# A change to a kernel

A Trainium2 kernel in Tile for eight cores. Each change is traced through the code before it is run; then its result is given, and at the end why.

## The inputs

From the reference program:

~~~python
D_MODEL = 1024
BATCH = 1
SEQ = 512
DEPTH = 1
N_Q_HEADS = 16
N_KV_HEADS = 2
HEAD_DIM = 64
Q_PER_KV = N_Q_HEADS // N_KV_HEADS
WINDOW = 128
BLOCK = 128
ROPE_THETA = 500000.0
ROPE_DIM = HEAD_DIM // 4
ATTN_W = N_Q_HEADS * HEAD_DIM
KV_W = N_KV_HEADS * HEAD_DIM
CONV_CH = D_MODEL
CONV_WIDTH = 31
D_FF = 2816
PLE_DIM = 256
EPS = 1e-6
NEG_INF = -1e30
SPLIT_SIZES = (ATTN_W, KV_W, KV_W, 2 * CONV_CH, 2 * D_MODEL)
D_IN = sum(SPLIT_SIZES)
kernel_name = "hybrid_swa_sink_conformer_conv_macaron_ple"
_drawn_inputs = setup_float32
def setup_float32(seed: int = 0) -> dict:
    key = jax.random.key(0)
    ks = jax.random.split(key, 32)
    def nrm(k, shape, scale):
        return jax.random.normal(k, shape, jnp.float32) * scale
    def gain(k, shape):
        return 1.0 + 0.05 * jax.random.normal(k, shape, jnp.float32)
    L = DEPTH
    return {
        "x": nrm(ks[0], (BATCH, SEQ, D_MODEL), 1.0),
        "p": nrm(ks[1], (DEPTH, BATCH, SEQ, PLE_DIM), 1.0),
        "ffn1_norm": gain(ks[2], (L, D_MODEL)),
        "ffn1_wgu": nrm(ks[3], (L, D_MODEL, 2 * D_FF), D_MODEL ** -0.5),
        "ffn1_wdown": nrm(ks[4], (L, D_FF, D_MODEL), D_FF ** -0.5),
        "mix_norm": gain(ks[5], (L, D_MODEL)),
        "w_in": nrm(ks[6], (L, D_MODEL, D_IN), D_MODEL ** -0.5),
        "q_norm": gain(ks[7], (L, HEAD_DIM)),
        "k_norm": gain(ks[8], (L, HEAD_DIM)),
        "sinks": nrm(ks[9], (L, N_Q_HEADS), 0.5),
        "attn_proj": nrm(ks[10], (L, ATTN_W, D_MODEL), ATTN_W ** -0.5),
        "dw_w": nrm(ks[11], (L, CONV_WIDTH, CONV_CH), CONV_WIDTH ** -0.5),
        "dw_b": nrm(ks[12], (L, CONV_CH), 0.02),
        "conv_ln_g": gain(ks[13], (L, CONV_CH)),
        "conv_ln_b": nrm(ks[14], (L, CONV_CH), 0.02),
        "conv_proj": nrm(ks[15], (L, CONV_CH, D_MODEL), CONV_CH ** -0.5),
        "w_out": nrm(ks[16], (L, D_MODEL, D_MODEL), D_MODEL ** -0.5),
        "ffn2_norm": gain(ks[17], (L, D_MODEL)),
        "ffn2_wgu": nrm(ks[18], (L, D_MODEL, 2 * D_FF), D_MODEL ** -0.5),
        "ffn2_wdown": nrm(ks[19], (L, D_FF, D_MODEL), D_FF ** -0.5),
        "ple_proj": nrm(ks[20], (L, PLE_DIM, D_MODEL), PLE_DIM ** -0.5),
        "ple_norm": gain(ks[21], (L, D_MODEL)),
        "ple_gate_norm": gain(ks[22], (L, D_MODEL)),
        "ple_gate_w": nrm(ks[23], (L, D_MODEL, D_MODEL), D_MODEL ** -0.5),
    }
def setup_float32(seed=0):
    import zlib
    import numpy as np
    out = dict(_drawn_inputs(seed))
    spreads = {}
    factors = {'ffn1_norm': 2.785,
     'mix_norm': 2.999,
     'q_norm': 8.0,
     'k_norm': 8.0,
     'sinks': 59.437,
     'dw_b': 4.876,
     'conv_ln_g': 3.26,
     'conv_ln_b': 8.0,
     'ffn2_norm': 3.318,
     'ple_gate_norm': 53.808,
     'ple_norm': 8.0}
    for name, (base, spread) in spreads.items():
        noise = np.random.default_rng([zlib.crc32(name.encode()), seed]).standard_normal(out[name].shape)
        drawn = base * np.exp(spread * noise) if base else spread * noise
        out[name] = __import__('jax').numpy.asarray(drawn.astype(out[name].dtype))
    for name, factor in factors.items():
        out[name] = (out[name] * factor).astype(out[name].dtype)
    return out
def setup_inputs():
    return {k: jnp.asarray(v).astype(jnp.bfloat16) for k, v in setup_float32(0).items()}
~~~

## The kernel

This version passes the check below. Parts that the changes do not touch are left out, as marked.

~~~python
import ml_dtypes
import numpy as np
import concourse.bass as bass
from concourse import mybir
BF = mybir.dt.bfloat16
F32 = mybir.dt.float32
FH = mybir.dt.float16
I32 = mybir.dt.int32
AF = mybir.ActivationFunctionType
OP = mybir.AluOpType
AX = mybir.AxisListType
NCORE = 8
S = 512
D = 1024
KB = 8
FF = 2816
FS = FF // NCORE
MB = [128, 128, 96]
NCH = 2
CT = S // NCH
TS = CT // NCORE
HT = TS // 2
EPS = 1e-6
NWARM = 10
NPE = (26, 23)
AW = ("core_a", "core_b", "hbm")
def input_shard_spec():
    return {
        "ffn1_wdown": (None, AW, None),
        "ffn2_wdown": (None, AW, None),
        "dw_w": (None, None, AW),
        "dw_b": (None, AW),
        "sinks": (None, AW),
    }
# ... lines 35 to 53 left out
def kernel(tc, ins, outs):
    nc = tc.nc
    out = outs[0]
    V, A, P, T = nc.vector, nc.scalar, nc.gpsimd, nc.tensor
# ... lines 58 to 68 left out
    ):
        def rx(name, shape, dt=FH):
            return [X.tile(shape, dt, name=f"{name}{h}") for h in range(NCH)]
# ... lines 72 to 75 left out
        r2 = [X.tile([128, NCORE, KB * TS], FH, name="r2_0")]
        r2h = [X.tile([128, NCORE, KB * TS // 2], FH, name=f"r2h{i}") for i in range(2)]
# ... lines 78 to 80 left out
        with tc.collective(replica_groups=[list(range(NCORE))], shared_outs=shared, sems=5 * NCH + 11) as cc:
            free_sems = list(cc.sems)
            def exch(dst, src, **kw):
                sem = free_sems.pop(0)
                inc = cc.remote_dma_broadcast_einops(dst[:], src[:], remote_sem=sem, **kw)
                cc.wait_inc(sem, inc, acquire=[dst[:]])
            def a2a(dst, src):
                exch(dst, src, rearrange="R p S f -> S p R f")
            def ag(dst, src):
                exch(dst, src, repeat="R p f -> S p R f")
            cb = W.tile([128, 640], BF, name="cb")
            cs = W.tile([128, 4, 2, 16], F32, name="cs")
            vecs = W.tile([80, 128], BF, name="vecs")
            g3b = W.tile([128, 3, 64], BF, name="g3b")
            snk = W.tile([128, 2], BF, name="snk")
            xw = X.tile([128, KB, D], BF, name="xw")
            xs = xw[:, 0:4, :]
            xnB = xw[:, 4:8, :].rearrange("p a (b s) -> p (a b) s", s=S)
            xnT = xnB.bitcast(FH)
            xo = X.tile([NCH * TS, D], BF, name="xo", tag="xoer")
            pown = X.tile([NCH * TS, 256], BF, name="pown")
            wgu1 = W.tile([128, KB, 2 * FS], BF, name="wgu1")
            wd1 = W.tile([128, 3, D], BF, name="wd1")
            wmx = W.tile([128, KB, 768], BF, name="wmx")
            wap = W.tile([128, KB, D], BF, name="wap")
            wcp = W.tile([128, KB, D], BF, name="wcp")
            wou = W.tile([128, KB, D], BF, name="wou")
            wgu2 = wgu1
            wd2 = wd1
            wpp = W.tile([128, 2, D], BF, name="wpp")
            wgt = xw
            warm = W.tile([128, 1], F32, name="warm")
# ... lines 113 to 115 left out
            v1 = W.tile([8, 128], BF, name="v1")
            A.dma_start(out=v1[:], in_=ins["ffn1_norm"][0, :].rearrange("(k p) -> k p", p=128))
            wz = X.tile([128, 128 + S], FH, name="kT")
            V.memset(wz[:], 0.0)
            def warmup(n):
                wp = PT.tile([128, 256], F32, name="wp", tag="tr")
                for _ in range(n):
                    T.matmul(wp[:], wz[:, 0:128], wz[:, 0:256], start=True, stop=True)
            warmup(NWARM)
            sy = nc.sync
            xr = ins["x"][0].rearrange("(t p) f -> p t f", p=128)
            for t in range(2):
                sy.dma_start(out=xs[:, t, :], in_=xr[:, t, :])
# ... lines 129 to 131 left out
            for nm, n in (("dw_b", 1), ("mix_norm", 8), ("ffn2_norm", 8), ("ple_gate_norm", 8),
                          ("ple_norm", 8), ("conv_ln_g", 8), ("conv_ln_b", 8)):
                P.dma_start(out=vecs[nrow:nrow + n, :], in_=ins[nm][0, :].rearrange("(k p) -> k p", p=128))
                vrow[nm] = nrow
                nrow += n
            vec_rows = nrow
            dww = W.tile([31, 128], BF, name="dww")
            P.dma_start(out=dww[:], in_=ins["dw_w"][0, :, :])
            P.dma_start(out=cb[:, 128:640], in_=cb_d[:, 128:640])
            P.dma_start(out=cs[:].rearrange("p a b c -> p (a b c)"), in_=cs_d[:, :])
            def hold(dma, ins_after):
                if ins_after is not None:
                    tc.add_manual_dep(dma.ins, ins_after.ins.name,
                                      mybir.DependencyInfo(mybir.DependencyClass.Sync, mybir.DependencyReason.DATA),
                                      reason="load after exchange")
            def load_gu(wt, src, after=None):
                v = src[0].rearrange("(k p) f -> p k f", p=128)
                for o in range(2):
                    for half in range(2):
                        hold(sy.dma_start(
                            out=wt[:, 4 * half:4 * half + 4, o * FS:(o + 1) * FS],
                            in_=v[:, 4 * half:4 * half + 4, bass.ds(pid * FS + o * FF, FS)]), after)
            def load_dn(wt, src, after=None):
                hold(sy.dma_start(out=wt[:, 0:2, :], in_=src[0, 0:256, :].rearrange("(i p) f -> p i f", p=128)), after)
                hold(sy.dma_start(out=wt[0:96, 2, :], in_=src[0, 256:352, :]), after)
            def load_sq(wt, src, ks, after=None):
                v = src[0].rearrange("(k p) f -> p k f", p=128)
                for k in ks:
                    hold(sy.dma_start(out=wt[:, k:k + 2, :], in_=v[:, k:k + 2, :]), after)
            load_gu(wgu1, ins["ffn1_wgu"])
            for t in range(2, 4):
                sy.dma_start(out=xs[:, t, :], in_=xr[:, t, :])
            load_dn(wd1, ins["ffn1_wdown"])
            for h in range(NCH):
                sy.dma_start(out=xo[h * TS:(h + 1) * TS, :], in_=ins["x"][0, bass.ds(pid * TS + h * CT, TS), :])
                sy.dma_start(out=pown[h * TS:(h + 1) * TS, :], in_=ins["p"][0, 0, bass.ds(pid * TS + h * CT, TS), :])
            vin = ins["w_in"][0].rearrange("(k p) f -> p k f", p=128)
            pk = pid // 4
            load_sq(wpp, ins["ple_proj"], (0,))
            def load_mx(parts, after=None):
                for c0, src0, n in parts:
                    hold(sy.dma_start(out=wmx[:, :, c0:c0 + n], in_=vin[:, :, bass.ds(src0, n)]), after)
            load_mx([(0, pid * 128, 128), (128, pk * 64 + 1024, 64), (192, pk * 64 + 1152, 64), (256, pid * 128 + 1280, 128)])
            late_mx = [(384, pid * 128 + 2304, 128), (512, pid * 256 + 3328, 256)]
# ... lines 176 to 178 left out
            identh = W.tile([128, 128], FH, name="identh")
            V.tensor_copy(identh[:], ident)
            ones = W.tile([128, 128], BF, name="ones")
            V.memset(ones[:], 1.0 / D)
            rmean = ones
            onef = W.tile([3, 128], BF, name="onef")
            epsf = W.tile([3, 64], BF, name="epsf")
            qT = X.tile([128, 2, 2, 128], FH, name="qT")
            def consts1a():
                for i, nm in enumerate(("q_norm", "q_norm", "k_norm")):
                    P.dma_start(out=g3b[:, i, :], in_=ins[nm][0, :].partition_broadcast(128))
            def consts1b():
                P.dma_start(out=snk[:], in_=ins["sinks"][0, :].partition_broadcast(128))
                P.dma_start(out=epsf[:], in_=eps_d[:, :])
            def consts1c():
                P.memset(onef[:], 1.0)
                P.memset(qT[:], 0.0)
            vt = W.tile([128, vec_rows], F32, name="vt")
            wdv = W.tile([128, 31], BF, name="wdv")
            wdf = W.tile([128, 31], F32, name="wdf")
            diag = W.tile([128, NPE[0], 128], BF, name="diag")
            def consts2():
                vt_p = PT.tile([128, 2, 128], BF, name="vt_p", tag="tr")
                T.transpose(vt_p[:, 0, 0:vec_rows], vecs[0:vec_rows, :], ident[0:vec_rows, 0:vec_rows])
                T.transpose(vt_p[:, 1, 0:31], dww[:], ident[0:31, 0:31])
                V.tensor_copy(vt[:], vt_p[:, 0, 0:vec_rows])
                V.tensor_scalar(wdv[:], vt_p[:, 1, 0:31], 0.5, None, OP.mult)
                V.tensor_copy(wdf[:], wdv[:])
                for j0 in range(0, NPE[0], 8):
                    j1 = min(NPE[0], j0 + 8)
                    P.tensor_tensor(
                        diag[:, j0:j1, :],
                        ident.unsqueeze(1).to_broadcast([128, j1 - j0, 128]),
                        wdv[:, j0:j1].unsqueeze(2).to_broadcast([128, j1 - j0, 128]), OP.mult)
            idf4 = W.tile([128, 128], FH, name="idf4")
            lnb = W.tile([128, 8], FH, name="lnb")
            gq = W.tile([128, 8], F32, name="gq")
            def vec(nm):
                return vt[:, vrow[nm]:vrow[nm] + 8]
            def bc(v, n):
                return v.unsqueeze(2).to_broadcast([128, v.shape[1], n])
            snf = W.tile([128, 2, 2], F32, name="snf")
            nsnf = W.tile([128, 2, 2], F32, name="nsnf")
            g3 = W.tile([128, 3, 64], F32, name="g3")
            def consts3():
                V.tensor_scalar(idf4[:], identh[:], 4.0, None, OP.mult)
                V.tensor_copy(lnb[:], vec("conv_ln_b"))
                V.tensor_scalar(gq[:], vec("ple_gate_norm"), 0.25, None, OP.mult)
                V.tensor_copy(snf[:], snk[:].unsqueeze(2).to_broadcast([128, 2, 2]))
                V.tensor_scalar(nsnf[:], snf[:], -1.0, None, OP.mult)
                V.tensor_scalar(g3[:, 0:2, :], g3b[:, 0:2, :], 0.125, None, OP.mult)
                V.tensor_copy(g3[:, 2, :], g3b[:, 2, :])
            vt1 = W.tile([128, 8], F32, name="vt1")
            def consts0():
                v1p = PT.tile([128, 8], BF, name="v1p", tag="tr")
                T.transpose(v1p[:], v1[:], ident[0:8, 0:8])
                V.tensor_copy(vt1[:], v1p[:])
            ub = X.tile([128, 30 + S], BF, name="ub")
            V.memset(ub[:, 0:30], 0.0)
            vs = X.tile([128, 5, 64], BF, name="vs")
            V.memset(vs[:, 0, :], 0.0)
            kT = wz
            def rsq_ops(ms, n, tag, out=None):
                y = Y.tile([128, n], F32, name="yy", tag="yy" + tag)
                a = Y.tile([128, n], F32, name="aa", tag="aa" + tag)
                t = Y.tile([128, n], F32, name="tt", tag="tt" + tag)
                out = y if out is None else out
                return out, [
                    lambda: V.tensor_scalar(y[:].bitcast(I32), ms.bitcast(I32), -0.5, float(0x5F3759DF), OP.mult, OP.add),
                    lambda: V.tensor_tensor(a[:], y[:], y[:], OP.mult),
                    lambda: V.tensor_tensor(t[:], a[:], ms, OP.mult),
                    lambda: V.tensor_scalar(a[:], t[:], 0.37524651, -1.25158828, OP.mult, OP.add),
                    lambda: V.tensor_tensor(a[:], a[:], t[:], OP.mult),
                    lambda: V.scalar_tensor_tensor(out[:], a[:], 1.87634259, y[:], OP.add, OP.mult)]
            def rsq(ms, n, tag, fill=(), out=None):
                out, ops = rsq_ops(ms, n, tag, out)
                fill = list(fill)
                for i, f in enumerate(ops):
                    f()
                    for g in fill[i:i + 1] if i < 4 else fill[i:] if i == 4 else ():
                        g()
                return out
            def addeps(ss, n, scale, tag):
                ms = Y.tile([128, n], F32, name="ms", tag="ms" + tag)
                V.tensor_scalar(ms[:], ss, scale, EPS, OP.mult, OP.add)
                return ms[:]
            def sumsq(sq, n, tag="sm"):
                pn = (PT if tag == "tr" else PS).tile([128, n], F32, name="pn", tag=tag)
                T.matmul(pn[:], onef[:], epsf[:, 0:n], start=True, stop=False)
                for k in range(KB):
                    T.matmul(pn[:], ones[:], sq[:, k, :], start=False, stop=(k == KB - 1))
                return pn[:]
            class Norm:
                def __init__(self, xT, nm, n):
                    self.xT, self.nm, self.n = xT, nm, n
                def sq(self, xg=None, eng=None, act=True):
                    n = self.n
                    self.q = Y.tile([128, KB, n], BF, name="sq", tag=f"sq{n}", bufs=2 if n == TS else 1)
                    if act == "V":
                        V.tensor_tensor(self.q[:], self.xT, self.xT, OP.mult)
                    elif act:
                        A.activation(self.q[:], self.xT, AF.Square)
                    if xg is None:
                        xg = Y.tile([128, KB, n], F32, name="xg", tag="k2" if n != TS else "k1", bufs=4 if n != TS else 5)
                    self.xg = xg
                    (eng or P).tensor_tensor(xg[:], self.xT, bc(vec(self.nm), n), OP.mult)
                    return self
                def mm(self, tag="sm"):
                    self.pn = sumsq(self.q, self.n, tag)
                    return self
                def rs_ops(self):
                    self.r, ops = rsq_ops(self.pn, self.n, f"r{self.n}")
                    self.rb = self.r[:].unsqueeze(1).to_broadcast([128, KB, self.n])
                    return ops
                def rs(self, fill=()):
                    self.r = rsq(self.pn, self.n, f"r{self.n}", fill)
                    self.rb = self.r[:].unsqueeze(1).to_broadcast([128, KB, self.n])
                    return self
                def out(self, outt):
                    return V.tensor_tensor(outt, self.xg[:], self.rb, OP.mult)
                def send(self, dst):
                    hs = Y.tile([128, KB * TS], FH, name="hs", tag="hs")
                    i = self.out(hs[:].rearrange("p (t k) -> p k t", k=KB))
                    ag(dst, hs)
                    return i
                def send2(self, dsts):
                    for c, dst in enumerate(dsts):
                        hs = Y.tile([128, KB * TS // 2], FH, name="hs", tag=f"hs{c}")
                        V.tensor_tensor(hs[:].rearrange("p (t k) -> p k t", k=4), self.xg[:, 4 * c:4 * c + 4], self.rb[:, 4 * c:4 * c + 4], OP.mult)
                        ag(dst, hs)
            xres = X.tile([128, NCH, KB, TS], F32, name="xres")
            xnd = {}
            def prepS(h):
                ss = Y.tile([128, 4], F32, name="ss", tag="ss")
                V.memset(ss[:, 2:3], 0.0)
                jk = [Y.tile([128, D], BF, name="jk", tag="k2", bufs=4) for _ in range(2)]
                sc = 1.0 / 32.0
                x1 = xs[:, 2 * h + 1, :]
                def second():
                    V.scalar_tensor_tensor(jk[1][:, 0:544], x1[:, 0:544], 1.0 / D, x1[:, 0:544], OP.mult, OP.mult, accum_out=ss[:, 1:2])
                    A.activation(jk[1][:, 544:D], x1[:, 544:D], AF.Square, scale=sc, accum_out=ss[:, 3:4])
                def fin(fill=()):
                    ms = Y.tile([128, 2], F32, name="ms", tag="msp")
                    V.scalar_tensor_tensor(ms[:], ss[:, 0:2], EPS, ss[:, 2:4], OP.add, OP.add)
                    rs = rsq(ms[:], 2, "p", fill)
                    for i in range(2):
                        dg = Y.tile([128, 128], FH, name="dgx", tag="dgx", bufs=2)
                        V.tensor_scalar(dg[:], identh[:], rs[:, i:i + 1], None, OP.mult)
                        xnd[2 * h + i] = dg
                return [lambda: A.activation(jk[0][:], xs[:, 2 * h, :], AF.Square, scale=sc, accum_out=ss[:, 0:1]), second, fin]
            def prepM(t, dg):
                pts = []
                for j in range(2):
                    pt = PM.tile([128, 4, 128], F32, name="pt", tag="mm")
                    for k in range(4):
                        T.matmul(pt[:, k, :], xs[:, t, 512 * j + 128 * k:512 * j + 128 * k + 128], dg, start=True, stop=True)
                    pts.append(pt)
                return pts
            def prepE(t, pts, xt):
                o = xt[:, :, 128 * t:128 * t + 128]
                V.tensor_tensor(o[:, 0:4], pts[0][:], bc(vt1[:, 0:4], 128), OP.mult)
                last = 3 if t % 2 == 0 else 4
                for k in range(last):
                    A.activation(o[:, 4 + k], pts[1][:, k], AF.Copy, scale=vt1[:, 4 + k:5 + k])
                return lambda: V.tensor_scalar(o[:, 7], pts[1][:, 3], vt1[:, 7:8], None, OP.mult)
            def prepR():
                pr = PT.tile([128, 2, 128], F32, name="prb", tag="tr")
                for t in range(2):
                    T.matmul(pr[:, t, :], ones[:], xnd[t][:], start=True, stop=True)
                rb0 = Y.tile([128, CT], F32, name="rb0", tag="k1", bufs=5)
                A.activation(rb0[:], pr[:].rearrange("p t q -> p (t q)"), AF.Copy, scale=float(D))
                xnd["rb"] = rb0
            def prep_own():
                pt = PT.tile([128, KB, NCH * TS], BF, name="pto", tag="tr")
                for k in range(KB):
                    T.transpose(pt[:, k, :], xo[:, 128 * k:128 * k + 128], ident[0:NCH * TS, 0:NCH * TS])
                A.copy(xres[:].rearrange("p h k t -> p k h t"), pt[:].rearrange("p k (h t) -> p k h t", h=NCH))
            ats = {}
            firsts = {}
            def first_of(*key):
                return firsts[key]
            def gu(key, wgu, rhs, i, mid=None, defer=False, mids={}):
                if i == 0:
                    ats[key] = Y.tile([128, 3, CT], FH, name="at", tag="at", bufs=2)
                at, m = ats[key], MB[i]
                pgs = []
                th = Y.tile([128, CT], F32, name="th", tag="th", bufs=3)
                for o in range(2):
                    pgs.append(PM.tile([128, CT], F32, name="pg", tag="mm"))
# ... lines 368 to 383 left out
            class GuRaw:
                def __init__(self, i):
                    key = ("a", 0)
                    if i == 0:
                        ats[key] = Y.tile([128, 3, CT], FH, name="at", tag="at", bufs=2)
                    self.at, self.i, self.m, self.pg = ats[key], i, MB[i], {}
                    self.th = Y.tile([128, CT], F32, name="th", tag="th", bufs=3)
                    self.ap = Y.tile([128, CT], F32, name="ap", tag="k1", bufs=5)
                def mm(self, o):
                    self.pg[o] = PM.tile([128, CT], F32, name="pg", tag="mm")
                    c = o * FS + self.i * 128
                    for k in range(KB):
                        mm = T.matmul(self.pg[o][0:self.m, :], wgu1[:, k, c:c + self.m], xnT[:, k, 0:CT], start=(k == 0), stop=(k == KB - 1))
                        firsts.setdefault(("a", 0), mm)
                def a(self):
                    V.tensor_tensor(self.ap[0:self.m, :], self.pg[0][0:self.m, :], xnd["rb"][0:self.m, :], OP.mult)
                def tanh(self):
                    A.activation(self.th[0:self.m, :], self.ap[0:self.m, :], AF.Tanh, scale=0.5)
                def silu(self):
                    V.scalar_tensor_tensor(self.th[0:self.m, :], self.th[0:self.m, :], 1.0, self.ap[0:self.m, :], OP.add, OP.mult)
                def r(self, eng=P):
                    eng.tensor_tensor(self.th[0:self.m, :], self.th[0:self.m, :], xnd["rb"][0:self.m, :], OP.mult)
                def fin(self):
                    V.tensor_tensor(self.at[0:self.m, self.i, :], self.th[0:self.m, :], self.pg[1][0:self.m, :], OP.mult)
            def parts_of(pds, mm, mid=None):
                (a0, _), (b0, _) = pds[0], pds[1]
                for f in (a0, b0):
                    mm(f, (0, 1))
                if mid is not None:
                    mid()
                for f0, f1 in pds:
                    for f in range(f0, f1):
                        mm(f, (2,) if f in (a0, b0) else (0, 1, 2))
                    yield f0
            def down(key, wd, rcv, mid=None):
                at = ats[key]
                snd = Y.tile([128, NCORE, KB * TS], FH, name="snd", tag="snd", bufs=2)
                sv = snd[:].rearrange("p r (f t) -> p f r t", t=TS)
                pd = {}
                def mm(f, ks):
                    b = f // 2
                    if b not in pd:
                        pd[b] = PM.tile([128, 2, CT], F32, name="pd", tag="mm")
                    for i in ks:
                        T.matmul(pd[b][:, f % 2, :], wd[0:MB[i], i, f * 128:f * 128 + 128], at[0:MB[i], i, :],
                                 start=(i == 0), stop=(i == 2))
                for f in parts_of([(f, f + 2) for f in range(0, KB, 2)], mm, mid):
                    src = pd[f // 2][:].rearrange("p j (r t) -> p j r t", t=TS)
                    if f == KB - 2:
                        V.tensor_copy(sv[:, f, :, :], src[:, 0])
                        last = A.copy(sv[:, f + 1, :, :], src[:, 1])
                    elif f % 4 == 0:
                        V.tensor_copy(sv[:, f:f + 2, :, :], src)
                    else:
                        A.copy(sv[:, f:f + 2, :, :], src)
                a2a(rcv, snd)
                return last
            def down_half(key, wd, rcv, hb):
                at = ats[key]
                snd = Y.tile([128, NCORE, KB * HT], FH, name="sndh", tag="snd", bufs=2)
# ... lines 444 to 446 left out
                def mm(f, ks):
                    f0, f1 = [p for p in pds if p[0] <= f < p[1]][0]
                    if f0 not in pd:
                        pd[f0] = PM.tile([128, f1 - f0, 128], F32, name="pdh", tag="mm")
                    for i in ks:
                        T.matmul(pd[f0][:, f - f0, :], wd[0:MB[i], i, 128 * f:128 * f + 128],
                                 at[0:MB[i], i, :].rearrange("p (r t) -> p r t", t=TS)[:, :, HT * hb:HT * hb + HT],
                                 start=(i == 0), stop=(i == 2))
                def ev(f0, f1, eng):
                    eng(sv[:, f0:f1], pd[f0][:].rearrange("p j (r t) -> p j r t", t=HT))
                for f0 in parts_of(pds, mm):
                    if f0 == 0:
                        ev(0, 4, A.copy)
                def fin():
                    ev(4, 6, V.tensor_copy)
                    ev(6, 8, A.copy)
                    a2a(rcv, snd)
                return fin
            def folds(rcv, h, eng=V):
                t1 = Y.tile([128, 4, KB * TS], FH, name="t1", tag="k2", bufs=4)
                t2 = Y.tile([128, 2, KB * TS], FH, name="t2", tag="k1", bufs=5)
                t3 = Y.tile([128, KB * TS], F32, name="t3", tag="k1", bufs=5)
                xv = xres[:, h].rearrange("p k t -> p (k t)")
                return [lambda: eng.tensor_tensor(t1[:], rcv[:, 0:4, :], rcv[:, 4:8, :], OP.add),
                        lambda: V.tensor_tensor(t2[:], t1[:, 0:2, :], t1[:, 2:4, :], OP.add),
                        lambda: V.tensor_tensor(t3[:], t2[:, 0, :], t2[:, 1, :], OP.add),
                        lambda: V.scalar_tensor_tensor(xv, t3[:], 0.25, xv, OP.mult, OP.add)]
            def fold(rcv, h):
                return [f() for f in folds(rcv, h)][0]
            def tail_fold(h):
                d = st[h]
                nrm = d["fn"] = Norm(None, "ple_gate_norm", TS)
                nrm.q = Y.tile([128, KB, TS], BF, name="sq", tag=f"sq{TS}", bufs=2)
                nrm.xg = Y.tile([128, KB, TS], BF, name="xgf", tag="xgf")
                parts = [(0, 0, KB), (1, 0, 4), (1, 4, KB)]
                pfs = []
                for hb, k0, k1 in parts:
                    pf = (PM if hb else PS).tile([128, k1 - k0, HT], F32, name="pf", tag="mm" if hb else "pc")
# ... lines 485 to 498 left out
                xh = d["xh"] = Y.tile([128, KB, TS], FH, name="xh", tag="sT")
                yield [lambda pf=pf, hb=hb, k0=k0, k1=k1: V.tensor_scalar(xh[:, k0:k1, HT * hb:HT * hb + HT], pf[:], 0.25, None, OP.mult)
                       for pf, (hb, k0, k1) in zip(pfs, parts)]
            def agv(g):
                return g[:].rearrange("p r (t k) -> p k (r t)", k=KB)
            st = [dict() for _ in range(NCH)]
            def mixA0(h):
                gv = agv(g1[h])
                ms_ = Y.tile([128, NCORE, 4 * TS], BF, name="msn", tag="k2", bufs=4)
                st[h].update(gv=gv, ms=ms_, mv=ms_[:].rearrange("p r (s t) -> p s r t", t=TS))
                pq = PM.tile([128, 2, CT], F32, name="pq", tag="mm")
                for t in range(2):
                    for k in range(KB):
                        mm_ = T.matmul(pq[:, t, :], gv[:, k, 128 * t:128 * t + 128], wmx[:, k, 0:256],
                                 start=(k == 0), stop=(k == KB - 1))
                        mm = mm_ if t == 0 and k == 0 else mm
                st[h]["pq"] = pq
                return mm
            def mixA1(h):
                pq = st[h]["pq"]
                sq = Y.tile([128, 2, 192], F32, name="sqq", tag="sqq")
                A.activation(sq[:], pq[:, :, 0:192], AF.Square)
                A.copy(vs[:, 1 + 2 * h:3 + 2 * h, :], pq[:, :, 192:256])
                ss = Y.tile([128, 6], F32, name="ssq", tag="ssq")
                zn = Y.tile([128, 2, 3, 64], F32, name="zn", tag="zn")
                st[h].update(zn=zn, ss=ss)
                return [lambda: V.tensor_reduce(ss[:].rearrange("p (a b) -> p a b", a=2), sq[:].rearrange("p a (b d) -> p a b d", d=64), AX.X, OP.add),
                        lambda: V.tensor_tensor(zn[:].rearrange("p a b d -> p a (b d)"), pq[:, :, 0:192],
                                                g3[:].rearrange("p b d -> p (b d)").unsqueeze(1).to_broadcast([128, 2, 192]), OP.mult)]
            def mixR(h):
                ms = addeps(st[h]["ss"][:], 6, 1.0 / 64, "q")
                st[h]["rs"], ops = rsq_ops(ms, 6, "q")
                return ops
            def mixB(h):
                zn, rs = st[h]["zn"], st[h]["rs"]
                zf = zn[:].rearrange("p a b d -> p (a b) d")
                qk = Y.tile([128, 2, 3, 64], FH, name="qk", tag="k1", bufs=5)
                qf = qk[:].rearrange("p a b d -> p (a b) d")
                zr = Y.tile([128, 2, 3, 16], F32, name="zr", tag="zr")
                ra = Y.tile([128, 2, 3, 16], F32, name="ra", tag="ra")
                rb = Y.tile([128, 2, 3, 16], F32, name="rb", tag="rb")
                cst = cs[:, 2 * h:2 * h + 2]
                def f_add():
                    V.tensor_tensor(qk[:, :, :, 0:16], ra[:], rb[:], OP.add)
                def f_rb(a_, b_):
                    V.tensor_tensor(rb[:, :, :, a_:a_ + 8], zr[:, :, :, b_:b_ + 8],
                                    cst[:, :, 1, a_:a_ + 8].unsqueeze(2).to_broadcast([128, 2, 3, 8]), OP.mult)
# ... lines 546 to 552 left out
            def mixU(h, o):
                gv = st[h]["gv"]
                if o == 0:
                    st[h]["pu"] = PM.tile([128, 2, CT], F32, name="pu", tag="mm")
                pu = st[h]["pu"]
                for k in range(KB):
                    mm = T.matmul(pu[:, o, :], wmx[:, k, 256 + 128 * o:384 + 128 * o], gv[:, k, :], start=(k == 0), stop=(k == KB - 1))
                return mm
            def mixU1(h):
                pu = st[h]["pu"]
                th = Y.tile([128, CT], F32, name="thu", tag="th", bufs=3)
                A.activation(th[:], pu[:, 1, :], AF.Tanh, scale=0.5)
                return lambda: V.scalar_tensor_tensor(ub[:, 30 + CT * h:30 + CT * h + CT], th[:], 1.0, pu[:, 0, :], OP.add, OP.mult)
            def mixG(h, o):
                gv, mv = st[h]["gv"], st[h]["mv"]
                pg = PM.tile([128, CT], F32, name="pgt", tag="mm")
                for k in range(KB):
                    T.matmul(pg[:], wmx[:, k, 512 + 128 * o:640 + 128 * o], gv[:, k, :], start=(k == 0), stop=(k == KB - 1))
                return lambda: A.activation(mv[:, 2 + o, :, :], pg[:].rearrange("p (r t) -> p r t", t=TS), AF.Tanh, scale=0.5)
            def mixT(h):
                qk = st[h]["qk"]
                pt = PT.tile([128, 4, 128], FH, name="pqk", tag="tr")
                for t in range(2):
                    T.transpose(pt[:, t, :], qk[:, t, 0:2, :].rearrange("p a d -> p (a d)"), identh[:])
                    for i in range(2):
                        T.transpose(pt[64 * i:64 * i + 64, 2 + t, :], qk[:, t, 2, :], identh[:], tile_position=(0, 64 * i))
                c0 = 128 + CT * h
                A.copy(kT[:, c0:c0 + CT].rearrange("p (t q) -> p t q", t=2), pt[:, 2:4, :])
                A.copy(qT[0:64, 0], pt[0:64, 0:2, :])
                return lambda: V.tensor_copy(qT[64:128, 1], pt[64:128, 0:2, :])
            def mixS(h, mid=None):
                mx = Y.tile([128, 2, 2], F32, name="mx", tag="mx")
                nm = Y.tile([128, 2, 2], F32, name="nm", tag="nm")
                es = Y.tile([128, 2, 2], F32, name="es", tag="es")
                ls = Y.tile([128, 2, 2], F32, name="ls", tag="ls")
                pr = Y.tile([128, 4, 256], BF, name="pr", tag="k2", bufs=4)
                pss = []
                for hd in range(2):
                    if hd and mid is not None:
                        mid()
                    ps = PM.tile([128, 2, 256], F32, name="ps", tag="mm")
# ... lines 594 to 598 left out
                def soft(hd):
                    def f_exp():
                        V.scalar_tensor_tensor(nm[:, hd, :], mx[:, hd, :], -1.0, nsnf[:, hd, :], OP.mult, OP.min)
                        for n in range(2):
                            A.activation(pr[:, 2 * hd + n, :], pss[hd][:, n, :], AF.Exp, bias=nm[:, hd, n:n + 1], accum_out=ls[:, hd, n:n + 1])
                    def f_es():
                        V.tensor_tensor(es[:, hd, :], snf[:, hd, :], nm[:, hd, :], OP.add)
                        A.activation(es[:, hd, :], es[:, hd, :], AF.Exp)
                    return [lambda: V.tensor_reduce(mx[:, hd, :], pss[hd][:], AX.X, OP.max), f_exp, f_es]
                st[h].update(ls=ls, es=es, pr=pr)
                return soft
            def conv(h, j0, j1=None):
# ... lines 611 to 613 left out
                if j0 == 0:
                    st[h]["pc"] = PS.tile([128, CT], F32, name="pc", tag="pc", bufs=1)
# ... lines 616 to 622 left out
            def convP(h, n, act=False):
                d = st[h]
                j = d.setdefault("cj", NPE[h])
                if j == NPE[h]:
                    d["cva"] = Y.tile([128, CT], F32, name="cva", tag="cva")
                    d["cvl"] = Y.tile([128, CT], FH, name="cvl", tag="cvl")
                for j in range(j, min(j + n, 31)):
                    src = ub[:, CT * h + j:CT * h + j + CT]
                    cvt = d["cva"] if j == NPE[h] else Y.tile([128, CT], FH, name="cvt", tag="cvt", bufs=2)
# ... lines 632 to 638 left out
            def mixP1(h, hd):
                d = st[h]
                ls, es = d["ls"], d["es"]
                if hd == 0:
                    d["rd"] = Y.tile([128, 2, 2], F32, name="rd", tag="rd")
                    d["dg"] = Y.tile([128, 4, 128], FH, name="dg", tag="k1", bufs=5)
                rd, dg = d["rd"], d["dg"]
                def f_dg(n):
                    V.tensor_scalar(dg[:, 2 * hd + n, :], identh[:], rd[:, hd, n:n + 1], None, OP.mult)
                return [lambda: V.tensor_tensor(ls[:, hd, :], ls[:, hd, :], es[:, hd, :], OP.add),
                        lambda: V.reciprocal(rd[:, hd, :], ls[:, hd, :]),
                        lambda: f_dg(0), lambda: f_dg(1)]
            def mixP2a(h, hd):
                d = st[h]
                pr, dg = d["pr"], d["dg"]
                if hd == 0:
                    d["pT"] = Y.tile([128, 8, 128], BF, name="pT", tag="k2", bufs=4)
                pp = d["pp", hd] = PM.tile([128, 4, 128], F32, name="pp", tag="mm")
                for i in range(2):
                    for b in range(2):
                        T.matmul(pp[:, 2 * i + b, :], pr[:, 2 * hd + i, 128 * b:128 * b + 128], dg[:, 2 * hd + i, :], start=True, stop=True)
            def mixP2b(h, hd):
                o, pp = st[h]["pT"][:, 4 * hd:4 * hd + 4, :], st[h]["pp", hd]
                if hd == 0 or h == 1:
                    A.copy(o, pp[:])
                else:
                    A.copy(o[:, 0:2], pp[:, 0:2, :])
                    V.tensor_copy(o[:, 2:4], pp[:, 2:4, :])
            def mixP3a(h, eng, mid=None):
                pT, mv, ms_ = st[h]["pT"], st[h]["mv"], st[h]["ms"]
                po = PT.tile([128, CT], F32, name="po", tag="tr")
                for hd in range(2):
                    if hd and mid is not None:
                        mid()
                    for n in range(2):
                        for b in range(2):
                            T.matmul(po[64 * hd:64 * hd + 64, 128 * n:128 * n + 128], vs[:, 2 * h + n + b, :],
                                     pT[:, 2 * (2 * hd + n) + b, :], start=(b == 0), stop=(b == 1))
                return lambda: eng(mv[:, 0, :, :], po[:].rearrange("p (r t) -> p r t", t=TS))
            def mixP3b(h):
                a2a(mr[h], st[h]["ms"])
            def sqmm(ps, w, rhs, fs=range(KB)):
                for f in fs:
                    for k in range(KB):
                        T.matmul(ps[:, f, :], w[:, k, 128 * f:128 * f + 128], rhs(k), start=(k == 0), stop=(k == KB - 1))
            def g4(ap):
                return ap.rearrange("p (r o) t -> p r o t", o=2)
            def postA(h):
                d = st[h]
                m = d["m"] = mr[h][:].rearrange("p r (s t) -> p r s t", t=TS)
                pn = PS.tile([128, TS], F32, name="pmu", tag="sm")
                for k in range(KB):
                    mm = T.matmul(pn[:], rmean[:], m[:, k, 1, :], start=(k == 0), stop=(k == KB - 1))
                mu = Y.tile([128, TS], FH, name="mu", tag="mu")
                yc = Y.tile([128, KB, TS], FH, name="yc", tag="k1", bufs=5)
                sq = Y.tile([128, KB, TS], BF, name="sqy", tag="sqy")
                yg = Y.tile([128, KB, TS], FH, name="yg", tag="k1", bufs=5)
                d.update(sq=sq, yg=yg)
                def f2():
                    V.tensor_tensor(yc[:], m[:, :, 1, :], mu[:].unsqueeze(1).to_broadcast([128, KB, TS]), OP.subtract)
                    A.activation(sq[:], yc[:], AF.Square)
                    P.tensor_tensor(yg[:], yc[:], bc(vec("conv_ln_g"), TS), OP.mult)
                return mm, [lambda: V.tensor_copy(mu[:], pn[:]), f2]
            def postB(h):
                d = st[h]
                d["pa"] = PM.tile([128, KB, TS], F32, name="pa", tag="mm")
                sqmm(d["pa"], wap, lambda k: d["m"][:, k, 0, :], range(6))
                postM(h)
                sqmm(d["pa"], wap, lambda k: d["m"][:, k, 0, :], range(6, KB))
                m1 = d["m1"] = Y.tile([128, KB, TS], BF, name="m1", tag="m1")
                return lambda: V.scalar_tensor_tensor(g4(m1[:]), d["m"][:, 0:4, 2:4, :], 1.0, g4(d["pa"][:]), OP.add, OP.mult)
            def postM(h):
                st[h]["pv"] = sumsq(st[h]["sq"], TS)
            def postV(h, fill=(), tail=None):
                d = st[h]
                yg = d["yg"]
                rs = rsq(d["pv"], TS, f"r{TS}", fill, Y.tile([128, TS], FH, name="rsv", tag="rsv"))
                V.tensor_tensor(yg[:], yg[:], rs[:].unsqueeze(1).to_broadcast([128, KB, TS]), OP.mult)
                V.tensor_tensor(yg[:], yg[:], bc(lnb[:], TS), OP.add)
                th = Y.tile([128, KB, TS], F32, name="thy", tag="k1", bufs=5)
                A.activation(th[:], yg[:], AF.Tanh, scale=0.5)
                if tail is not None:
                    tail()
                sT = d["sT"] = Y.tile([128, KB, TS], BF, name="sT", tag="sT")
                V.scalar_tensor_tensor(sT[:], th[:], 1.0, yg[:], OP.add, OP.mult)
            def postC(h):
                d = st[h]
                pcv = PM.tile([128, KB, TS], F32, name="pcv", tag="mm")
                sqmm(pcv, wcp, lambda k: d["sT"][:, k, :])
                m2 = Y.tile([128, KB, TS], F32, name="m2", tag="k1", bufs=5)
                V.scalar_tensor_tensor(g4(m2[:]), d["m"][:, 4:8, 2:4, :], 1.0, g4(pcv[:]), OP.add, OP.mult)
                mg = d["mg"] = Y.tile([128, KB, TS], BF, name="mg", tag="mg")
                V.scalar_tensor_tensor(mg[:], m2[:], 0.5, d["m1"][:], OP.mult, OP.add)
            def postX(h):
                px = PM.tile([128, KB, TS], F32, name="px", tag="mm")
                sqmm(px, wou, lambda k: st[h]["mg"][:, k, :])
                return lambda: V.scalar_tensor_tensor(xres[:, h], px[:], 0.5, xres[:, h], OP.mult, OP.add)
            eT = X.tile([128, KB, NCH * TS], F32, name="eT")
            pl = {}
            def ple1():
                n = NCH * TS
                pt = PT.tile([128, 2, n], BF, name="ptp", tag="tr")
                for k in range(2):
                    T.transpose(pt[:, k, :], pown[:, 128 * k:128 * k + 128], ident[0:n, 0:n])
                pl["t"] = Y.tile([128, 2, n], BF, name="pTt", tag="pTt")
                V.tensor_copy(pl["t"][:], pt[:])
            def ple2():
                n = NCH * TS
                pe = PM.tile([128, KB, n], F32, name="pe", tag="mm")
                for f in range(KB):
                    for k in range(2):
                        T.matmul(pe[:, f, :], wpp[:, k, 128 * f:128 * f + 128], pl["t"][:, k, :], start=(k == 0), stop=(k == 1))
                er = pl["er"] = X.tile([128, KB, n], F32, name="er", tag="xoer")
                A.copy(er[:], pe[:])
                pl["n"] = Norm(er[:], "ple_norm", n)
            def ple3():
                n = pl["n"].rs()
                V.scalar_tensor_tensor(eT[:], n.xg[:], 0.5, n.rb, OP.mult, OP.mult)
            def finS(h, eng):
                d = st[h]
                xgf = Y.tile([128, KB, TS], BF, name="xgf", tag="xgf")
                d["fn"] = Norm(xres[:, h], "ple_gate_norm", TS).sq(xgf, eng)
            def finM(h):
                d = st[h]
                d["pgg"] = []
                for c in range(2):
                    pg = PM.tile([128, 4, TS], F32, name="pgg", tag="mm")
                    for f in range(4):
                        for k in range(KB):
                            T.matmul(pg[:, f, :], wgt[:, k, 512 * c + 128 * f:512 * c + 128 * f + 128], d["fn"].xg[:, k, :],
                                     start=(k == 0), stop=(k == KB - 1))
                    d["pgg"].append(pg)
            def finB(h, c):
                d = st[h]
                rb = d["fn"].r[:].unsqueeze(1).to_broadcast([128, 4, TS])
                zf = Y.tile([128, 4, TS], F32, name="zgf", tag="zgf", bufs=2)
                z = Y.tile([128, 4, TS], FH, name="zg", tag="zg", bufs=2)
                V.tensor_tensor(zf[:], d["pgg"][c][:], rb, OP.mult)
                yield
                A.activation(zf[:], zf[:], AF.Tanh, scale=0.5)
                yield
                V.scalar_tensor_tensor(z[:], zf[:], 1.0, eT[:, 4 * c:4 * c + 4, TS * h:TS * h + TS], OP.add, OP.mult)
                d["ot", c] = z
            def finC(h, c):
                d = st[h]
                ot, xh, p0 = d["ot", c], d["xh"], 64 * c
                pt = PT.tile([128, 2, 128], F32, name="ptf", tag="tr")
                for k in range(4):
                    q = p0 + TS * (k // 2)
                    T.matmul(pt[q:q + TS, k % 2, :], xh[:, 4 * c + k, :], identh[:], start=True, stop=False, tile_position=(0, q))
                    T.matmul(pt[q:q + TS, k % 2, :], ot[:, k, :], identh[:], start=False, stop=True, tile_position=(0, q))
                fs = Y.tile([128, 256], BF, name="fs", tag="fs", bufs=2)
                d["fs", c] = fs
                eng = A.copy if c == 0 else V.tensor_copy
                return lambda: eng(fs[p0:p0 + 64, :], pt[p0:p0 + 64, :, :].rearrange("p a b -> p (a b)"))
            def finE(h, a, b):
                ag(frt[h][a:b, :, :], st[h]["fs", a // 64][a:b, :])
            def finD(h, a, eng):
                col = 8 * a
                eng.dma_start(out=out[0, CT * h:CT * h + CT, col:col + 256].rearrange("(r t) f -> t r f", t=TS),
                              in_=frt[h][a:a + TS, :, :])
            def xn(h):
                return lambda k: xnT[:, k, CT * h:CT * h + CT]
            ET = mybir.EngineType
            with tc.manual_schedule():
                gu1 = lambda h, i, **kw: gu(("a", h), wgu1, xn(h), i, **kw)
                nop = lambda: None
                run = lambda fs: [f() for f in fs]
                s0 = prepS(0)
                s0[0]()
                m0 = prepM(0, ident)
                consts0()
                m1 = prepM(1, ident)
                warmup(14)
                f = prepE(0, m0, xnT)
                s0[1]()
                prepE(1, m1, xnT)
                f()
                s0[2]()
                consts1a()
                consts1b()
                u0, u1, u2 = [GuRaw(i) for i in range(3)]
                u0.mm(0)
                u1.mm(0)
                prepR()
                s1 = prepS(1)
                s1[0]()
                u0.mm(1)
                u0.a()
                u1.mm(1)
                u1.a()
                u0.tanh()
                s1[1]()
                u1.tanh()
                u2.mm(0)
                def f_c():
                    u1.silu()
                    u1.r()
                def f_b():
                    u0.silu()
                    u0.r()
                s1[2]([nop, f_b, nop, f_c])
                u2.mm(1)
                u2.a()
                u2.tanh()
                u0.fin()
                consts1c()
                u1.fin()
                m2 = prepM(2, xnd[2][:])
                u2.silu()
                u2.r(V)
                f = prepE(2, m2, xnT)
                u2.fin()
                m3 = prepM(3, xnd[3][:])
                consts2()
                prepE(3, m3, xnT)
                f()
                i = down(("a", 0), wd1, r1[0], mid=prep_own)
                load_mx(late_mx, i)
                load_sq(wap, ins["attn_proj"], (0,), i)
                consts3()
                gu1(1, 0)
# ... lines 861 to 867 left out
                d = gu1(1, 2, mid=n0.mm, defer=True)
                n0.rs([nop, d[0], nop, nop, d[1]])
                i = n0.send(g1[0])
                load_sq(wap, ins["attn_proj"], (2,), i)
                i = down(("a", 1), wd1, r1[1])
                load_sq(wap, ins["attn_proj"], (4, 6), i)
                load_sq(wcp, ins["conv_proj"], (0, 2, 4, 6), i)
                fl = folds(r1[1], 1, P)
                ple2()
# ... lines 877 to 879 left out
                ssq, zn = mixA1(0)
                u1 = mixU1(0)
                fl[0]()
                ssq()
                R = mixR(0)
# ... lines 885 to 889 left out
                fb[1]()
                u1()
                run(fb[2:])
                run(fl[1:3])
# ... lines 894 to 903 left out
                sf = mixS(0, n1.mm)
                s0, s1, r = sf(0), sf(1), n1.rs_ops()
                s0[0]()
                s0[1]()
                r[0]()
                s0[2]()
                s1[0]()
                r[1]()
                s1[1]()
                r[2]()
                s1[2]()
                r[3]()
                p = mixP1(0, 0)
# ... lines 917 to 930 left out
                i = mixP3a(0, V.tensor_copy)()
                load_sq(wou, ins["w_out"], (0, 2, 4, 6), i)
                load_gu(wgu1, ins["ffn2_wgu"], i)
                load_dn(wd1, ins["ffn2_wdown"], i)
                mixP3b(0)
                mixA0(1)
# ... lines 937 to 941 left out
                R = mixR(1)
# ... lines 943 to 948 left out
                postV(0, [R[2], R[3], R[4], R[5], lambda: (fb[0](), fb[1]())], lambda: run(fb[2:]))
                u1 = mixU1(1)
                tg()
                tq = mixT(1)
                u1()
                tq()
                m1()
# ... lines 956 to 983 left out
                g2v = [[g[h][:].rearrange("p r (t k) -> p k (r t)", k=4) for g in g2] for h in range(NCH)]
                gu2 = lambda h, i, **kw: gu(("b", h), wgu1, lambda k: g2v[h][k // 4][:, k % 4, :], i, **kw)
                d = gu2(0, 0, defer=True)
                d[0]()
# ... lines 988 to 1009 left out
                xh = st[0]["xh"] = Y.tile([128, KB, TS], FH, name="xh", tag="m1")
                P.tensor_copy(xh[:], xres[:, 0])
                st[1]["xr"] = Y.tile([128, KB, TS], FH, name="xr", tag="mg")
# ... lines 1013 to 1056 left out
~~~

## The check

Each version is built for the chip and then run in the instruction-level simulator with its race detector on. The run must end, and the outputs must be finite and agree with the reference within bounds. A version can fail by a data race, a semaphore race, a deadlock, NaN or inf, wrong values, a read of memory that it has not written, or a refusal by the build. The simulator fills memory that was never written with NaN and refuses most reads of bytes that still belong to an earlier tile. Tile gives a tile its slot at its first write; tiles of one tag take their slots in the order in which the code first writes them, while other ready work may be reordered; a deadlock over slots is found when the kernel is built.

## Change 1, to the kernel above

~~~diff
--- before.py
+++ after.py
@@ -144,9 +144,9 @@
                     tc.add_manual_dep(dma.ins, ins_after.ins.name,
                                       mybir.DependencyInfo(mybir.DependencyClass.Sync, mybir.DependencyReason.DATA),
                                       reason="load after exchange")
-            def load_gu(wt, src, after=None):
+            def load_gu(wt, src, after=None, os=(0, 1)):
                 v = src[0].rearrange("(k p) f -> p k f", p=128)
-                for o in range(2):
+                for o in os:
                     for half in range(2):
                         hold(sy.dma_start(
                             out=wt[:, 4 * half:4 * half + 4, o * FS:(o + 1) * FS],
@@ -158,9 +158,10 @@
                 v = src[0].rearrange("(k p) f -> p k f", p=128)
                 for k in ks:
                     hold(sy.dma_start(out=wt[:, k:k + 2, :], in_=v[:, k:k + 2, :]), after)
-            load_gu(wgu1, ins["ffn1_wgu"])
+            load_gu(wgu1, ins["ffn1_wgu"], os=(0,))
             for t in range(2, 4):
                 sy.dma_start(out=xs[:, t, :], in_=xr[:, t, :])
+            load_gu(wgu1, ins["ffn1_wgu"], os=(1,))
             load_dn(wd1, ins["ffn1_wdown"])
             for h in range(NCH):
                 sy.dma_start(out=xo[h * TS:(h + 1) * TS, :], in_=ins["x"][0, bass.ds(pid * TS + h * CT, TS), :])
@@ -309,7 +310,7 @@
             xres = X.tile([128, NCH, KB, TS], F32, name="xres")
             xnd = {}
             def prepS(h):
-                ss = Y.tile([128, 4], F32, name="ss", tag="ss")
+                ss = Y.tile([128, 4], F32, name="ss", tag="ss", bufs=2)
                 V.memset(ss[:, 2:3], 0.0)
                 jk = [Y.tile([128, D], BF, name="jk", tag="k2", bufs=4) for _ in range(2)]
                 sc = 1.0 / 32.0
@@ -814,44 +815,47 @@
                 s0[1]()
                 prepE(1, m1, xnT)
                 f()
+                s1 = prepS(1)
+                s1[0]()
                 s0[2]()
                 consts1a()
                 consts1b()
+                s1[1]()
                 u0, u1, u2 = [GuRaw(i) for i in range(3)]
                 u0.mm(0)
                 u1.mm(0)
                 prepR()
-                s1 = prepS(1)
-                s1[0]()
+                u2.mm(0)
                 u0.mm(1)
-                u0.a()
-                u1.mm(1)
-                u1.a()
-                u0.tanh()
-                s1[1]()
-                u1.tanh()
-                u2.mm(0)
-                def f_c():
-                    u1.silu()
-                    u1.r()
-                def f_b():
+                def f0():
+                    u0.a()
+                    u0.tanh()
+                def f1():
+                    u1.a()
+                    u1.tanh()
+                def f2():
+                    u2.a()
+                    u2.tanh()
+                def f3():
                     u0.silu()
                     u0.r()
-                s1[2]([nop, f_b, nop, f_c])
+                s1[2]([f0, f1, f2, nop, f3])
+                u1.mm(1)
+                u1.silu()
+                u1.r()
                 u2.mm(1)
-                u2.a()
-                u2.tanh()
-                u0.fin()
-                consts1c()
-                u1.fin()
-                m2 = prepM(2, xnd[2][:])
                 u2.silu()
                 u2.r(V)
+                u0.fin()
+                u1.fin()
+                consts1c()
+                m2 = prepM(2, xnd[2][:])
                 f = prepE(2, m2, xnT)
                 u2.fin()
                 m3 = prepM(3, xnd[3][:])
+                f()
                 consts2()
-                prepE(3, m3, xnT)
+                f = prepE(3, m3, xnT)
                 f()
                 i = down(("a", 0), wd1, r1[0], mid=prep_own)
                 load_mx(late_mx, i)
~~~

### Trace

1. Hunks in order.
 - `load_gu` gains `os=(0, 1)` and loops `for o in os`. The first load is split: o=0 before the x rows t=2,3, and o=1 after them. It touches `wgu1` columns 0:352 and 352:704, and `xs[:, 2:4]`.
 - `ss` gets `bufs=2` (tag "ss", [128,4] F32).
 - In the schedule, `prepS(1)`, `s1[0]` and `s1[1]` move ahead of `s0[2]` or just behind it. `u2.mm(0)` moves before `u0.mm(1)`.
 - `a`, `tanh` and `u0.silu/r` become fills of `s1[2]`. `u1.mm(1)` follows. The `fin` calls, `consts1c` and `consts2` move.
 - `prepE(2)`'s deferred op runs after `prepM(3)`, and `prepE(3)`'s returned op is now called. Among the tags touched: "mm" (PSUM), "th", "k1", "k2", "dgx", "tr".

2. The load split. The calls `os=(0,)` and `os=(1,)` each issue two halves, k 0:4 and 4:8. Their destination is `o * FS:(o + 1) * FS` and their source `pid * FS + o * FF`, so the four DMAs together equal the old four. The later `load_gu(wgu1, ins["ffn2_wgu"], i)` passes `i` as `after` and gets the default pair. Is any load left behind a wait on compute? `hold` with `after=None` adds nothing, so the queue is not blocked. The name `os` is only a parameter. Closed.

3. `ss` lifetimes. `prepS(0)` writes `ss[:,2:3]` first, then `s0[0]` writes column 0 and `s0[1]` columns 1 and 3. `prepS(1)` now memsets its own `ss` before `s0[2]` reads the first one. With one slot, that memset would wait for a read standing behind it on the Vector queue. With `bufs=2` the second tile takes the other slot. All four columns of the second tile are written (memset, `s1[0]`, and `s1[1]` twice) before `fin` reads `ss[:, 0:2]` and `ss[:, 2:4]`. The growth is one tiny slot. Closed by `bufs=2`.

4. `jk` under "k2", `bufs=4`. Two tiles per `prepS` make four, and they are write-only. No other printed "k2" user comes in between. `s1[0]` reads `xs[:, 2, :]` and `s1[1]` reads `xs[:, 3, :]`, both filled by the t=2,3 DMAs. Those now wait on nothing but the queue, so Scalar and Vector waiting for them cannot close a cycle. `xnT` lies in `xw[:, 4:8]`, disjoint from `xs`.

5. Small tags in the two `fin` calls. `yyp`, `aap`, `ttp` and `msp` are used by `s0[2]` and then entirely later by `s1[2]`; the last reads in `s0[2]` are Vector ops ahead in the same stream. `dgx` has two slots: `s0[2]` fills `xnd[0]` and `xnd[1]`, which `prepR` reads as moving operands. `s1[2]` writes its pair after `prepR` in code, so it waits for those matmuls. The matmuls need only `ones`, `xnd` and a "tr" slot. No cycle.

6. Fill distribution. `rsq` runs fill[0] after op 0, fill[1] after op 1, fill[2] after op 2, fill[3] (`nop`) after op 3, and `fill[4:]` after op 4. With `[f0, f1, f2, nop, f3]` every function runs once.
 - f0: `u0.a` reads `pg[0]` and `rb`, then tanh.
 - f1 and f2 do the same for u1 and u2; `u2.mm(0)` stands earlier in code.
 - f3: `u0.silu` reads th and ap, then `u0.r` on Pool, with SBUF operands only.
 The closures bind `u1` late, but they run before `u1 = mixU1(0)`. The names `f0` to `f3` do not reach `parts_of` or `postA`, which have locals of their own.

7. "mm" slots. The pool's size is on a line left out. The unchanged start puts `prepM(0)` and `prepM(1)` (four tiles) before any `prepE`, which makes four slots likely but does not prove them. With four: u0.0→s0, u1.0→s1, u2.0→s2, u0.1→s3. Then u1.1→s0 after `u0.a`, u2.1→s1 after `u1.a`, m2a→s2 after `u2.a`, m2b→s3 after `u0.fin`, m3a→s0 after `u1.fin`, m3b→s2 after `prepE(2)`'s Vector op. Is any releasing reader behind its claimant in code? `u0.a` and `u1.a` are in `s1[2]`, before `u1.mm(1)`. `u0.fin` and `u1.fin` precede `prepM(2)` and `u2.fin` precedes `prepM(3)`. Each release stands first. The next claims, by `down`, reuse s1 and s3; m2b's last reader is the deferred `f()`, now before `consts2`. No deadlock.

8. "k1" (five) holds `rb0` and three `ap`, which is four. "th" (three) holds u0, u1, u2; the next claimant is in `gu1(1, 0)`, after all `fin`. `at` is first written at `u0.fin`, and all three slices are written (0:128, 0:128, 0:96) before `down(("a", 0))`.

9. Cross-engine waits.
 - Vector: `u0.silu` waits for Scalar's tanh, which waits for `u0.a` ahead of it on Vector.
 - Scalar's order is `s1[0]`, `s1[1]`, the `rb0` copy, then the tanhs. The `rb0` copy waits for `prepR` on TensorE, behind `u0.mm(0)` and `u1.mm(0)`, which need xnT columns 0:256 and wgu1 o=0. Those are written earlier by `prepE` and the DMA.
 - `u0.fin` waits for Pool's `u0.r`, which waits for `u0.silu`. `u2.r(V)` stands after `u2.silu` on Vector.
 All edges point backwards in code.

10. `consts1c` writes `onef` and `qT` after the Pool `r` calls. `onef` is first used in `sumsq`, at `n0.mm` during `gu1(1, 2)`; `qT` is used from `mixT`. Both come later. `consts2` needs a "tr" slot after `prb`, which Scalar has read by then; `vt` and `diag` are used later still.

11. The deferred `prepE` op. For t=2, `last` is 3, so Scalar writes rows 4 to 6 and `f()` must write row 7. It runs before `f` is rebound to `prepE(3)`'s result, so row 7 is written. For t=3, `last` is 4, so Scalar already wrote row 7 of columns 384:512, and the returned lambda writes `o[:, 7]` again on Vector. Is this a race or a bank collision? Both read the same PSUM bank, and the Trainium skill says two different engines reading one bank and quadrant together also raise the collision. Tile orders same-bank accesses by two engines and tracks the write-after-write. The second write is `pts[1][:, 3]` times `vt1[:, 7:8]`, the same product that Scalar forms with `scale=`, so the value is unchanged up to rounding. The PSUM source and fp16 SBUF output match the t=0 call. Redundant, harmless.

12. Do the xnT writes of `prepE(2)` conflict with the raw matmuls? Those read `xnT[:, k, 0:CT]`, columns 0:256, and `prepE(2)` writes 256:384. Disjoint. `xnd[2]` and `xnd[3]` are set by `s1[2]`, before `prepM(2)`.

13. Weighing. The riskiest new accesses are the early second `ss` tile, closed by `bufs=2`, and the repeated write of row 7 at t=3, closed by tracked ordering and an equal value. The PSUM slot walk closes with four slots. No fault stands, so the forecast is a pass; what remains open is the unseen pool sizes.

Verdict before the run: it passes the check (chance of passing: 90 in 100).

### Result

The version passed the check.

## Why change 1 passed

A near version deadlocked:

~~~text
concourse.bass_interp.DeadlockException: Deadlock detected!
Tile ss_277 (needed by I-278, InstMemset from kernel.py::314) is waiting for a slot of tag 'ss' (without tag= or offset=, a tile's tag is its name) of pool 'tmp' (bufs=1); all of that tag's slots are held by ss_222.
If the tiles on a line above must be live at the same time, raise bufs= for their tag or give some of them another tag.
Core 0, ins I-283, InstTensorScalarPtr from kernel.py::323 deadlocked waiting for instruction I-278, InstMemset from kernel.py::314 to start in instruction I-283
[cut]
~~~

From that version to this one:

~~~diff
--- before.py
+++ after.py
@@ -311,5 +311,5 @@
             xnd = {}
             def prepS(h):
-                ss = Y.tile([128, 4], F32, name="ss", tag="ss")
+                ss = Y.tile([128, 4], F32, name="ss", tag="ss", bufs=2)
                 V.memset(ss[:, 2:3], 0.0)
                 jk = [Y.tile([128, D], BF, name="jk", tag="k2", bufs=4) for _ in range(2)]
~~~

The change could most easily have broken at the statistics tile `ss`. After the change `s1 = prepS(1)` stands ahead of `s0[2]()`. So the second call's `V.memset(ss[:, 2:3], 0.0)` is traced before `fin` of the first call reads `ss[:, 0:2]` and `ss[:, 2:4]`.

With one slot the second tile can be written only after the first is released, and the first is released only after that later read. The memset and that read are both Vector instructions and the read stands behind the memset in that engine's queue, so the read cannot run first. `bufs=2` gives the second tile a slot of its own.

The near version lacks only that. Its message says `ss_277`, needed by the `InstMemset`, waits for a slot of tag 'ss' with `bufs=1`, held by `ss_222`. The `InstTensorScalarPtr` named as blocked on that memset is at line 323, nine lines below the memset at line 314; counted in the printed code, that is the `scalar_tensor_tensor` in `fin` that reads `ss`.

The kernel before the change also had one slot. There `s0[2]()` came before `s1 = prepS(1)`, so the first tile's last read preceded the second's first write.

Two rules decide: a tile gets its slot at its first write, from the check's text, and inside `with tc.manual_schedule():` each engine issues its instructions in the order in which the kernel wrote them. The message shows both waits.

On a chip. No chip run of this version is shown, and a pass in the simulator leaves that open.

The trace in hindsight. The forecast was right, and step 3 decided it: it found the early memset against the later read and closed it with `bufs=2`, which the near version's run confirms.

Step 4 is right that no other printed "k2" user comes in between the two `prepS` calls; the four `jk` tiles fill the four slots. 

Step 7 rested on a pool size that is left out, and inferred at least four "mm" slots from the unchanged start; the pass settles that no slot cycle arises. It also settles the repeated write of `o[:, 7]` at t=3 in step 11 as harmless in the simulator.

To carry over. When a call that first writes a tile is moved ahead of the last read of an earlier tile of the same tag, check that the tag has a slot for each tile then live.
